# A change to a kernel

A Trainium2 kernel in Tile. Each change is traced through the code before it is run; then its result is given, and at the end why.

## The inputs

From the reference program:

~~~python
D_MODEL = 1024
BATCH = 1
SEQ = 256
DEPTH = 2
MLA_HEADS = 4
MLA_NOPE = 128
MLA_ROPE = 64
MLA_V = 128
MLA_Q_RANK = 384
MLA_KV_RANK = 256
ROPE_THETA = 10000.0
DIFF_HEADS = 4
DIFF_QK = 64
DIFF_V = 2 * DIFF_QK
MIX_WIDTH = MLA_HEADS * MLA_V + DIFF_HEADS * DIFF_V
IN_SIZES = (MLA_Q_RANK, MLA_KV_RANK, MLA_ROPE,
            DIFF_HEADS * 2 * DIFF_QK, DIFF_HEADS * 2 * DIFF_QK, DIFF_HEADS * DIFF_V)
IN_COLS = MLA_Q_RANK + MLA_KV_RANK + MLA_ROPE + 3 * DIFF_HEADS * 2 * DIFF_QK
NUM_BUCKETS = 32
MAX_DISTANCE = 128
D_FF_DENSE = 2816
N_EXPERTS = 8
TOP_K = 2
D_FF_EXPERT = 3584
N_DENSE = (DEPTH + 1) // 2
N_MOE = DEPTH // 2
DN_ALPHA = (2 * DEPTH) ** 0.25
DN_BETA = (8 * DEPTH) ** -0.25
BLOCK_Q = 128
kernel_name = "hybrid_mla_diffattn_deepnorm_moe"
_drawn_inputs = setup_inputs
def setup_inputs(seed: int = 0) -> dict:
    key = jax.random.key(seed)
    ks = jax.random.split(key, 24)
    def nrm(k, shape, scale):
        return jax.random.normal(k, shape, jnp.float32) * scale
    col_scale = jnp.concatenate([jnp.ones((IN_COLS - DIFF_HEADS * DIFF_V,), jnp.float32),
                                 jnp.full((DIFF_HEADS * DIFF_V,), DN_BETA, jnp.float32)])
    return {
        "x": nrm(ks[0], (BATCH, SEQ, D_MODEL), 1.0),
        "rel_bias": nrm(ks[1], (NUM_BUCKETS, DIFF_HEADS), 0.5),
        "w_in": nrm(ks[2], (DEPTH, D_MODEL, IN_COLS), D_MODEL ** -0.5) * col_scale,
        "mla_q_norm": 1.0 + nrm(ks[3], (DEPTH, MLA_Q_RANK), 0.02),
        "mla_kv_norm": 1.0 + nrm(ks[4], (DEPTH, MLA_KV_RANK), 0.02),
        "mla_w_uq": nrm(ks[5], (DEPTH, MLA_Q_RANK, MLA_HEADS * (MLA_NOPE + MLA_ROPE)), MLA_Q_RANK ** -0.5),
        "mla_w_uk": nrm(ks[6], (DEPTH, MLA_KV_RANK, MLA_HEADS * MLA_NOPE), MLA_KV_RANK ** -0.5),
        "mla_w_uv": nrm(ks[7], (DEPTH, MLA_KV_RANK, MLA_HEADS * MLA_V), MLA_KV_RANK ** -0.5 * DN_BETA),
        "diff_lambda": nrm(ks[8], (DEPTH, 4, DIFF_QK), 0.1),
        "diff_norm": 1.0 + nrm(ks[9], (DEPTH, DIFF_V), 0.02),
        "w_o": nrm(ks[10], (DEPTH, MIX_WIDTH, D_MODEL), MIX_WIDTH ** -0.5 * DN_BETA),
        "ln1_g": 1.0 + nrm(ks[11], (DEPTH, D_MODEL), 0.02),
        "ln1_b": nrm(ks[12], (DEPTH, D_MODEL), 0.02),
        "ln2_g": 1.0 + nrm(ks[13], (DEPTH, D_MODEL), 0.02),
        "ln2_b": nrm(ks[14], (DEPTH, D_MODEL), 0.02),
        "ffn_w_gate": nrm(ks[15], (N_DENSE, D_MODEL, D_FF_DENSE), D_MODEL ** -0.5 * DN_BETA),
        "ffn_w_up": nrm(ks[16], (N_DENSE, D_MODEL, D_FF_DENSE), D_MODEL ** -0.5 * DN_BETA),
        "ffn_w_down": nrm(ks[17], (N_DENSE, D_FF_DENSE, D_MODEL), D_FF_DENSE ** -0.5 * DN_BETA),
        "moe_router": nrm(ks[18], (N_MOE, D_MODEL, N_EXPERTS), D_MODEL ** -0.5),
        "moe_w_gate": nrm(ks[19], (N_MOE, N_EXPERTS, D_MODEL, D_FF_EXPERT), D_MODEL ** -0.5 * DN_BETA),
        "moe_w_up": nrm(ks[20], (N_MOE, N_EXPERTS, D_MODEL, D_FF_EXPERT), D_MODEL ** -0.5 * DN_BETA),
        "moe_w_down": nrm(ks[21], (N_MOE, N_EXPERTS, D_FF_EXPERT, D_MODEL), D_FF_EXPERT ** -0.5 * DN_BETA),
    }
def setup_inputs(seed=0):
    import zlib
    import numpy as np
    out = dict(_drawn_inputs(seed))
    spreads = {}
    factors = {'mla_q_norm': 8.0, 'mla_kv_norm': 8.0, 'diff_lambda': 4.604, 'diff_norm': 8.0}
    for name, (base, spread) in spreads.items():
        noise = np.random.default_rng([zlib.crc32(name.encode()), seed]).standard_normal(out[name].shape)
        drawn = base * np.exp(spread * noise) if base else spread * noise
        out[name] = __import__('jax').numpy.asarray(drawn.astype(out[name].dtype))
    for name, factor in factors.items():
        out[name] = (out[name] * factor).astype(out[name].dtype)
    return out
~~~

## The kernel

This version passes the check below. Parts that the changes do not touch are left out, as marked.

~~~python
import math
from contextlib import ExitStack, nullcontext
import numpy as np
import concourse.bass as bass
import concourse.bacc as bacc
import concourse.tile as tile
from concourse import mybir
from concourse.bass_utils import run_bass_kernel_spmd
from concourse.masks import make_identity
F32 = mybir.dt.float32
F32R = mybir.dt.float32r
BF16 = mybir.dt.bfloat16
# ... lines 13 to 16 left out
PSUM = bass.MemoryType.PSUM
DRAM = bass.MemoryType.DRAM
P = 128
S = 256
D = 1024
KD = D // P
# ... lines 23 to 27 left out
E = 8
FE = 3584
RAW, RAW2 = 4, 2
ORDER = [3, 4, 1, 0, 5, 6, 7, 2]
NBUCKET = 32
# ... lines 33 to 39 left out
def constants():
# ... lines 41 to 45 left out
    half = NBUCKET // 2
    nf = np.maximum(n, 1).astype(f)
    large = half + (np.log(nf / f(half)) / f(math.log(MAXDIST / half)) * f(NBUCKET - half)).astype(np.int32)
    bucket = np.where(n < half, n, np.minimum(large, NBUCKET - 1))
# ... lines 50 to 57 left out
    return bass.AP(tensor=ap.tensor, offset=ap.offset, ap=[[0, n]] + [list(d) for d in ap.ap])
class Route:
    def __init__(self, nc, a, pool, n_experts):
        self.nc, self.pool, self.n = nc, pool, n_experts
        gp, dve = nc.gpsimd, nc.vector
        self.rt = pool.tile([P, KD, E], F32, name="rt")
        self.rt_dram = a['moe_router'][0].rearrange("(k p) e -> p k e", p=P)
        self.iota = pool.tile([P, S], F32, name="iota")
        gp.iota(self.iota, pattern=[[1, S]], base=0, channel_multiplier=0, allow_small_or_imprecise_dtypes=True)
        self.oh = pool.tile([P, 2, P], F32, name="oh")
# ... lines 68 to 88 stand in the diff
        n = 0
        for l, r in ((rl, xT[0]), (rh, xT[0]), (rh, xT[1])):
# ... lines 91 to 108 stand in the diff
            lj = lg[:, t].unsqueeze(1).to_broadcast([P, E, E])
            li = lg[:, t].unsqueeze(2).to_broadcast([P, E, E])
            dve.tensor_tensor(cmp[:, t], lj, li, ALU.is_gt)
            dve.tensor_tensor(eq[:, t], lj, li, ALU.is_equal)
            dve.tensor_mul(eq[:, t], eq[:, t], self.low)
            dve.tensor_add(cmp[:, t], cmp[:, t], eq[:, t])
        dve.tensor_reduce(rank.rearrange("p t e -> p (t e)"), cmp.rearrange("p t i j -> p (t i) j"),
                          axis=AX.X, op=ALU.add)
        dve.tensor_scalar(self.maskb, rank, 1.5, None, op0=ALU.is_lt)
        dve.tensor_scalar(self.maskf, rank, 1.5, None, op0=ALU.is_lt)
    def places(self, ps_pool):
        nc, pool, tri, maskb, lg = self.nc, self.pool, self.tri, self.maskb, self.lg
        dve, act, pe = nc.vector, nc.scalar, nc.tensor
        ps = ps_pool.tile([P, 512], F32, name="tr")
        pe.matmul(ps[:, 0:E], tri[:, 0], maskb[:, 0], start=True, stop=True)
        pe.matmul(ps[:, E:2 * E], tri[:, 1], maskb[:, 0], start=True, stop=False)
        pe.matmul(ps[:, E:2 * E], tri[:, 0], maskb[:, 1], start=False, stop=True)
        pe.matmul(ps[:, 2 * E:3 * E], tri[:, 1], maskb[:, 0], start=True, stop=False)
        pe.matmul(ps[:, 2 * E:3 * E], tri[:, 1], maskb[:, 1], start=False, stop=True)
        self.pos = pool.tile([P, 2, E], F32, name="pos")
# ... lines 129 to 135 stand in the diff
            act.activation(gate[:, t], lg[:, t], AF.Exp, bias=nv[:, t:t + 1])
        dve.tensor_mul(gate, gate, self.maskf)
        dve.tensor_reduce(nv[:, 2:], gate, axis=AX.X, op=ALU.add)
        dve.reciprocal(nv[:, 2:], nv[:, 2:])
        for t in range(2):
            dve.tensor_scalar(gate[:, t], gate[:, t], nv[:, 2 + t:3 + t], None, op0=ALU.mult)
    def onehot(self, e, off):
        for t in range(2):
            self.nc.vector.tensor_scalar(self.oh[:, t], self.iota[:, off:off + P], self.pos[:, t, e:e + 1],
                                         self.maskf[:, t, e:e + 1], op0=ALU.is_equal, op1=ALU.mult)
        return self.oh
    def counts(self):
        return [self.nc.values_load(self.cnti[0:1, e:e + 1], min_val=0, max_val=S) for e in range(self.n)]
def body(ctx, nc, tc, a, out, n_experts=E):
    sync, act, dve, pool, pe = nc.sync, nc.scalar, nc.vector, nc.gpsimd, nc.tensor
    const = ctx.enter_context(tc.tile_pool(name="const", bufs=1))
    raw = ctx.enter_context(tc.tile_pool(name="raw", bufs=RAW))
    dram = ctx.enter_context(tc.tile_pool(name="dram", bufs=1, space=DRAM))
    ident = const.tile([P, P], F32, name="ident")
    make_identity(nc, ident)
    neghalf = const.tile([P, 8], F32, name="neghalf")
    pool.memset(neghalf, -0.5)
    x_sb = const.tile([P, 2, D], F32, name="x_sb")
    def load(ap, src):
        sync.dma_start(ap, src)
        return ap
    def piece(src, parts=1):
        k, n = src.shape[1], src.shape[2]
        t = raw.tile([P, 4096], F32, name="piece")
        v = t[:, :k * n].rearrange("p (a b) -> p a b", b=n)
        for i in range(parts):
            ks = slice(i * k // parts, (i + 1) * k // parts)
            load(v[:, ks], src[:, ks])
# ... lines 169 to 171 left out
    ps_acc = ctx.enter_context(tc.tile_pool(name="ps_acc", bufs=4, space=PSUM))
    ps_mm = ctx.enter_context(tc.tile_pool(name="ps_mm", bufs=2, space=PSUM))
    ps_tr = ctx.enter_context(tc.tile_pool(name="ps_tr", bufs=2, space=PSUM))
    hd = const.tile([P, 2, 512], F32, name="hd")
    route = Route(nc, a, const, n_experts)
    attn = ExitStack()
    units = attn.enter_context(tc.tile_pool(name="units", bufs=1))
    pre = attn.enter_context(tc.tile_pool(name="pre", bufs=1))
    with tc.tile_pool(name="split", bufs=4, side="right") as sp, \
            tc.tile_pool(name="work", bufs=1, side="right") as wk:
# ... lines 182 to 206 left out
        def bias_tables():
            tabp = ps_tr.tile([P, 512], F32, name="tr")
# ... lines 209 to 217 left out
        def bias_flipped(shifted):
# ... lines 219 to 222 left out
            for hp in range(2):
                fl = ps_tr.tile([P, 512], F32, name="tr")
# ... lines 225 to 227 left out
            lam = wk.tile([P, DEPTH, 2], F32, name="ss")
# ... lines 229 to 239 left out
        def split_into(h, lo, src, late=False):
            hi = act.activation(h, src, AF.Copy)
            with tc.issue_after(norm[-1].ins) if late and norm else nullcontext():
                return hi, dve.tensor_sub(lo, src, h.bitcast(F32))
        def split(src):
            k, n = src.shape[1], src.shape[2]
            h = sp.tile([P, 1024], F32R, name="wh")
            lo = sp.tile([P, 1024], F32R, name="wl")
            hv = h[:, :k * n].rearrange("p (a b) -> p a b", b=n)
            lv = lo[:, :k * n].rearrange("p (a b) -> p a b", b=n)
            split_into(hv, lv, src, late=True)
            return hv, lv
        def early_split(src, hp, hn, lp, ln):
            k, n = src.shape[1], src.shape[2]
            pair = [p_.tile([P, 1024], F32, name=x).rearrange("p (a b) -> p a b", b=n).bitcast(F32R)
                    for p_, x in ((hp, hn), (lp, ln))]
            split_into(*pair, src)
            return pair
        UNITS = ["qT", "kT", "v", "L0", "L1a", "L1b", "cq", "rk"]
        def unit(name):
            return units.tile([P, 1024], F32, name=name)
        def split_units(srcs):
            out_ = []
            for i, src in enumerate(srcs):
                pair = [unit(UNITS[2 * i + j])[:, :].rearrange("p (a b) -> p a b", b=src.shape[2]).bitcast(F32R)
                        for j in range(2)]
                split_into(*pair, src)
                out_.append(tuple(pair))
            return out_
        def mm3(ps, lt, rt, start, stop):
            pe.matmul(ps, lt[1], rt[0], start=start, stop=False)
            pe.matmul(ps, lt[0], rt[0], start=False, stop=False)
            pe.matmul(ps, lt[0], rt[1], start=False, stop=stop)
        def products(parts):
            for ps, lt, rt, start, stop in parts:
                pe.matmul(ps, lt[0], rt[0], start=start, stop=False)
                pe.matmul(ps, lt[0], rt[1], start=False, stop=False)
            for ps, lt, rt, start, stop in parts:
                pe.matmul(ps, lt[1], rt[0], start=False, stop=stop)
        def at(pair, *idx):
            return tuple(p[idx] for p in pair)
        ALL = slice(None)
        TS = [slice(t * P, (t + 1) * P) for t in range(2)]
        xT = [wk.tile([P, 2, KD, P], F32R, name=n) for n in ("xTh", "xTl")]
        mT = xT
        def to_xT(t, ps_pool=ps_tr, tag="tr"):
            for q in range(2):
                tp = ps_pool.tile([P, 512], F32, name=tag)
                for j in range(4):
                    k = 4 * q + j
                    pe.transpose(tp[:, j * P:(j + 1) * P], x_sb[:, t, k * P:(k + 1) * P], ident)
                last = split_into(*at(xT, ALL, t, slice(4 * q, 4 * q + 4)), tp.rearrange("p (k n) -> p k n", k=4))
            return last
        def power(dst, src, n):
            pool.tensor_tensor(dst, src, neghalf[:, :n], ALU.pow)
        def gain_bias(g, b, l):
            gt = wk.tile([P, D], F32, name="ln_g")
            bt = wk.tile([P, D], F32, name="ln_b")
# ... lines 298 to 300 left out
        def layer_norm(t, gb, src):
            st = wk.tile([P, 2, 6], F32, name="st", bufs=2)
            for hf in range(2):
                z = x_sb[:, t, hf * 512:(hf + 1) * 512]
                dve.scalar_tensor_tensor(z, z, ALPHA, src[hf], op0=ALU.mult, op1=ALU.add)
                dve.bn_stats(st[:, hf], z)
            mv = wk.tile([P, 2], F32, name="mv", bufs=2)
            rs = wk.tile([P, 1], F32, name="rs", bufs=2)
# ... lines 309 to 311 left out
            for hf in range(2):
                hs = slice(hf * 512, (hf + 1) * 512)
                z = x_sb[:, t, hs]
                dve.scalar_tensor_tensor(z, z, mv[:, 0:1], gb[0][:, hs], op0=ALU.subtract, op1=ALU.mult)
                last = dve.scalar_tensor_tensor(z, z, rs, gb[1][:, hs], op0=ALU.mult, op1=ALU.add)
            return last
        def proj_T(pc, n, evac):
            for m in range(n):
                w = split(pc[:, :, m * P:(m + 1) * P])
                ps = ps_mm.tile([P, 512], F32, name="mm")
                for k in range(KD):
                    mm3(ps[:, :S], at(w, ALL, k), at(xT, ALL, ALL, k), k == 0, k == KD - 1)
                evac(m, ps[:, :S])
        def proj(pc, lT, kt, evac):
            ks, n = pc.shape[1], pc.shape[2]
            pss = [ps_acc.tile([P, 512], F32, name="acc") for _ in range(2)]
            for k0 in range(0, ks, 2):
                kn = min(2, ks - k0)
                w = split(pc[:, k0:k0 + kn])
                for k in range(k0, k0 + kn):
                    for t in range(2):
                        mm3(pss[t][:, :n], at(lT, ALL, t, kt + k), at(w, ALL, k - k0), k == 0, k == ks - 1)
# ... lines 334 to 339 left out
        def out_proj(pss, lT, w, wk0, k, t, first, last):
            for hf in range(2):
                mm3(pss[t][hf], at(lT, ALL, t, k), at(w, ALL, wk0, slice(hf * 512, (hf + 1) * 512)), first, last)
        def mixer(l, begin):
# ... lines 344 to 358 left out
            slabs = [pdv[:, k:k + 2] for k in range(0, KD, 2)]
            ps = [ps_mm.tile([P, 512], F32, name="mm") for _ in range(2)]
            def values(t, k):
                return ps[t], at(xT, ALL, t, k), at(wdv[k // 2], ALL, k % 2), k == 0, k == KD - 1
            if l == 0:
# ... lines 364 to 367 left out
                for k in range(KD):
                    for t in range(2):
                        mm3(*values(t, k))
            else:
                wdv = split_units(slabs)
                for t in range(2):
                    begin(t)
                    products([values(t, k) for k in range(KD)])
# ... lines 376 to 382 left out
            ss = wk.tile([P, 4], F32, name="ss")
# ... lines 384 to 386 left out
            def rotate(dst, src, t, n):
                c = rope[:, t, 0].unsqueeze(1).to_broadcast([P, n, 32])
                s = rope[:, t, 1].unsqueeze(1).to_broadcast([P, n, 32])
                tmp = pre.tile([P, 4, 2, 32], F32, name="ropet")
# ... lines 391 to 404 left out
            proj(pcq, xT, 0, square_sum(0, cq, QR))
            wuk = early_split(puk, wk, "ln_g", wk, "ln_b")
# ... lines 407 to 414 left out
            for t in range(2):
                dve.tensor_scalar(cq[:, t], raw_c[t], ss[:, t:t + 1], None, op0=ALU.mult)
                dve.tensor_scalar(ck[:, t, :KVR], raw_c[2 + t][:, :KVR], ss[:, 2 + t:3 + t], None, op0=ALU.mult)
                for j0, n, src, g in ((0, 3, cq, gq), (3, 2, ck, gkv)):
                    tp = ps_tr.tile([P, 512], F32, name="tr")
                    for j in range(n):
                        pe.transpose(tp[:, j * P:(j + 1) * P], src[:, t, j * P:(j + 1) * P], ident)
# ... lines 422 to 428 left out
                tp = ps_tr.tile([P, 512], F32, name="tr")
                pe.transpose(tp[:, :P], krr[:, t].rearrange("p a b -> p (a b)"), ident)
# ... lines 431 to 434 left out
            def transposed(src, dst, i):
                for kt in range(i + 1):
                    tp = ps_tr.tile([P, 512], F32, name="tr")
                    for h in range(HEADS):
                        pe.transpose(tp[:, h * P:(h + 1) * P], src[:, h, kt * P:(kt + 1) * P], ident)
                    act.activation(dst[kt][:, :, TS[i]], tp.rearrange("p (h n) -> p h n", h=HEADS), AF.Copy)
            def softmax(L):
                nm = wk.tile([P, 4], F32, name="nm", bufs=4)
                sm = wk.tile([P, 4], F32, name="sm", bufs=4)
# ... lines 444 to 449 left out
            for i in range(2):
# ... lines 451 to 457 left out
                for hp in range(2):
                    pss = [bank(2 * hp) for _ in range(2)]
                    for hh in range(2):
                        for c in range(2):
                            h, cs = 2 * hp + hh, slice(c * 64, (c + 1) * 64)
# ... lines 463 to 471 left out
                for h in range(HEADS):
                    hs = slice(h, h + 1)
                    dve.tensor_scalar(L[1][:, h], L[1][:, h], s1[:, hs], None, op0=ALU.mult)
                    dve.scalar_tensor_tensor(L[0][:, h], L[0][:, h], s0[:, hs], L[1][:, h],
# ... lines 476 to 480 left out
            for h in range(HEADS):
                w = split(puq[:, :, h * 192:h * 192 + P])
# ... lines 483 to 491 left out
            for t in range(2):
# ... lines 493 to 498 left out
                tp = ps_tr.tile([P, 512], F32, name="tr")
                for j in range(2):
                    pe.transpose(tp[:, j * P:(j + 1) * P],
                                 qr[:, 2 * j:2 * j + 2].rearrange("p h d -> p (h d)"), ident)
                dve.tensor_copy(qrT[:, :, TS[t]], tp[:, :S].rearrange("p (j n) -> p j n", j=2))
            for h in range(HEADS):
                hs = slice(h * P, (h + 1) * P)
                ps = bank(h)
                for k in range(2):
                    mm3(ps[:, :S], at(wuk, ALL, k, hs), at(cT, ALL, ALL, 3 + k), k == 0, k == 1)
# ... lines 509 to 515 left out
            for i in range(2):
                transposed(diff_L[i][0], aT, i)
                ps = ps_acc.tile([P, 512], F32, name="acc")
                for h in range(HEADS):
                    hs = slice(h * P, (h + 1) * P)
                    for kt in range(i + 1):
                        pe.matmul(ps[:, hs], aT[kt][:, h, TS[i]], dv[:, kt, hs], start=kt == 0, stop=kt == i)
                o = pre.tile([P, HEADS, P], F32, name="do")
                pv = ps.rearrange("p (h d) -> p h d", h=HEADS)
                sq = wk.tile([P, 4], F32, name="sq", bufs=2)
# ... lines 526 to 531 left out
                tp = ps_tr.tile([P, 512], F32, name="tr")
                for h in range(HEADS):
                    pe.transpose(tp[:, h * P:(h + 1) * P], o[:, h], ident)
# ... lines 535 to 539 left out
            for i in range(2):
# ... lines 541 to 544 left out
                for hp in range(2):
# ... lines 546 to 549 left out
                    for hh in range(2):
                        rs = slice(hh * 64, (hh + 1) * 64)
# ... lines 552 to 564 left out
            def latent_values(i):
                ps = ps_mm.tile([P, 512], F32, name="mm")
                for h in range(HEADS):
                    hs = slice(h * P, (h + 1) * P)
                    for kt in range(i + 1):
                        pe.matmul(ps[:, hs], v[:, kt, hs], aT[kt][:, h, TS[i]], start=kt == 0, stop=kt == i)
                split_into(*at(mT, ALL, i, slice(0, 4)), ps.rearrange("p (h n) -> p h n", h=HEADS))
            for k in range(4):
                w = split(pwo[1][:, k:k + 1])
# ... lines 574 to 579 left out
            w = [split(pwo[0][:, k:k + 1]) for k in range(4)]
# ... lines 581 to 587 left out
        def dense_ffn(l, begin):
# ... lines 589 to 593 left out
            for c0, cn in chunks:
                cs = slice(c0 * P, (c0 + cn) * P)
                pc = [piece(w[:, :, cs]) for w in (wg, wu)]
                pd = piece(wd[:, c0:c0 + cn])
                hT = [pre.tile([P, 2, 4, P], F32, name=f"aT{j}").bitcast(F32R) for j in range(2)]
                if c0 == 0:
                    w = split_units([p_[:, k:k + 4] for p_ in pc for k in (0, 4)])
                    pst = [[p_.tile([P, 512], F32, name=n) for _ in range(2)] for p_, n in ((ps_mm, "mm"), (ps_acc, "acc"))]
                    for t in range(2):
                        begin(t)
                        ps = pst[t]
                        products([(ps[m][:, :S], at(xT, ALL, t, k), at(w[2 * m + k // 4], ALL, k % 4),
                                   k == 0, k == KD - 1) for m in range(2) for k in range(KD)])
                    for t in range(2):
                        ps = pst[t]
                        sg = wk.tile([P, S], F32, name="sg", bufs=2)
                        act.activation(sg, ps[0][:, :S], AF.Silu)
                        dve.tensor_mul(sg, sg, ps[1][:, :S])
                        tp = ps_tr.tile([P, 512], F32, name="tr")
                        for j in range(2):
                            pe.transpose(tp[:, j * P:(j + 1) * P], sg[:, j * P:(j + 1) * P], ident)
                        split_into(*at(hT, ALL, t, slice(0, 2)), tp[:, :S].rearrange("p (j n) -> p j n", j=2))
                    pss = [[ps_acc.tile([P, 512], F32, name="acc") for _ in range(2)] for _ in range(2)]
                else:
                    for j in range(cn):
                        ps = ps_mm.tile([P, 512], F32, name="mm")
                        for m in range(2):
                            w = split(pc[m][:, :, j * P:(j + 1) * P])
                            for k in range(KD):
                                mm3(ps[:, m * S:(m + 1) * S], at(w, ALL, k), at(xT, ALL, ALL, k), k == 0, k == KD - 1)
                        sg = wk.tile([P, S], F32, name="sg", bufs=2)
                        act.activation(sg, ps[:, :S], AF.Silu)
                        dve.tensor_mul(sg, sg, ps[:, S:])
                        split_into(*at(hT, ALL, ALL, j), sg.rearrange("p (t n) -> p t n", t=2))
                if c0 + cn < nf:
                    for j in range(cn):
                        w = split(pd[:, j:j + 1])
                        for t in range(2):
                            out_proj(pss, hT, w, 0, j, t, c0 + j == 0, False)
                else:
                    w = [split(pd[:, j:j + 1]) for j in range(cn)]
                    for t in range(2):
                        for j in range(cn):
                            out_proj(pss, hT, w[j], 0, j, t, False, j == cn - 1)
# ... lines 638 to 643 left out
        route.fetch()
        begin = mixer(1, begin)
        attn.close()
        raw2 = ctx.enter_context(tc.tile_pool(name="raw2", bufs=RAW2))
        gate = ExitStack()
        units = gate.enter_context(tc.tile_pool(name="gate", bufs=1))
        w0 = []
        for n in ('moe_w_gate', 'moe_w_up'):
            w0.append(piece(rows(a[n][0, ORDER[0]])[:, :, :512], 2))
        w0[0] = split_units([w0[0][:, k:k + 2] for k in range(0, KD, 2)])
# ... lines 654 to 660 stand in the diff
        for t in range(2):
            ps = [(ps_acc if t else ps_mm).tile([P, 512], F32, name="acc" if t else "mm") for _ in range(2)]
            for m in range(2):
                products([(ps[m], at(xT, ALL, t, k), at(w0[m][k // 2], ALL, k % 2), k == 0, k == KD - 1)
                          for k in range(KD)])
            act.activation(hd[:, t], ps[0], AF.Silu)
            dve.tensor_mul(hd[:, t], hd[:, t], ps[1])
        gate.close()
        raw3 = ctx.enter_context(tc.tile_pool(name="raw3", bufs=2))
    moe(ctx, nc, tc, a, out, (raw, raw2, raw3), x_sb, hd, route, ident, neghalf, (ps_acc, ps_mm, ps_tr), n_experts)
def moe(ctx, nc, tc, a, out, raws, x_sb, hd, route, ident, neghalf, psums, n_experts):
    sync, act, dve, pool, pe = nc.sync, nc.scalar, nc.vector, nc.gpsimd, nc.tensor
    ps_acc, ps_mm, ps_tr = psums
    mk = ctx.enter_context(tc.tile_pool(name="mpick", bufs=2))
    sp = ctx.enter_context(tc.tile_pool(name="msplit", bufs=3))
    mc = ctx.enter_context(tc.tile_pool(name="mconst", bufs=1))
    wk = ctx.enter_context(tc.tile_pool(name="mwork", bufs=2))
    def split_into(h, lo, src):
        act.activation(h, src, AF.Copy)
        dve.tensor_sub(lo, src, h.bitcast(F32))
    acc = mc.tile([P, 2, D], F32, name="acc")
    iota, iota4, pos, gate = route.iota, route.iota4, route.pos, route.gate
    cnt = route.counts()
    NC = FE // 512
    def picked(src, oh, j0, n=P):
        tp = ps_tr.tile([P, 512], F32, name="tr")
        for j in range(4):
            for t in range(2):
                pe.matmul(tp[:, j * n:(j + 1) * n], src[:, t, (j0 + j) * P:(j0 + j + 1) * P], oh[:, t, :n],
                          start=t == 0, stop=t == 1)
        return tp
# ... lines 692 to 698 stand in the diff
                              op0=ALU.is_equal, op1=ALU.mult)
            pe.transpose(tp[:, t * P:(t + 1) * P], so[:, t], ident)
        act.activation(sc, tp[:, :S], AF.Copy)
    xg = [mc.tile([P, KD, P], F32R, name=n) for n in ("xgh", "xgl")]
    xg2 = mc.tile([P, KD, P], F32, name="xg2")
    h2 = mc.tile([P, 512], F32, name="h2")
    hT2 = mc.tile([P, 512], F32, name="hT2")
    def prepare(e, sc):
        oh = route.oh if e == ORDER[0] else route.onehot(e, 0)
        for q in range(2):
            ks = slice(4 * q, 4 * q + 4)
            split_into(xg[0][:, ks], xg[1][:, ks], slots(picked(x_sb, oh, 4 * q)))
        if e == ORDER[0]:
            act.activation(hT2, picked(hd, oh, 0), AF.Copy)
# ... lines 713 to 718 stand in the diff
        hv = h.rearrange("p (a b) -> p a b", b=n)
        lv = lo.rearrange("p (a b) -> p a b", b=n)
        split_into(hv, lv, src)
        return hv, lv
    def mm3(ps, lt, rt, start, stop):
        pe.matmul(ps, lt[1], rt[0], start=start, stop=False)
        pe.matmul(ps, lt[0], rt[0], start=False, stop=False)
        pe.matmul(ps, lt[0], rt[1], start=False, stop=stop)
    HS = [slice(0, 512), slice(512, D)]
    class Many:
        spare = (ps_acc, "acc")
        def __init__(self, e, first):
            self.y = [ps_acc.tile([P, 512], F32, name="acc") for m in range(2)]
            if first:
                self.hT = self.parts(hT2)
        def parts(self, tp):
            hT = [wk.tile([P, 512], F32R, name=n, bufs=1) for n in ("hTh", "hTl")]
            split_into(hT[0], hT[1], tp)
# ... lines 737 to 757 stand in the diff
            pass
        def turned(self):
            tp = ps_tr.tile([P, 512], F32, name="tr")
            for j in range(4):
                pe.transpose(tp[:, j * P:(j + 1) * P], self.h[:, j * P:(j + 1) * P], ident)
# ... lines 763 to 769 stand in the diff
                if j % 2:
                    free(j // 2)
        def end(self, total):
            act.activation(hd[:, 0], self.y[0], AF.Copy)
            dve.tensor_copy(hd[:, 1], self.y[1])
    class Few:
        spare = (ps_acc, "acc")
        def __init__(self, e, first):
            self.xg = xg2[:, :, :64]
            dve.tensor_add(self.xg, *(x[:, :, :64].bitcast(F32) for x in xg))
            self.y = ps_acc.tile([P, 512], F32, name="acc")
            self.hT = slots(hT2)[:, :, :64]
        def pair(self, ps, lt, rts, start, stop):
            for g in range(2):
# ... lines 784 to 802 stand in the diff
            tp = ps_tr.tile([P, 512], F32, name="tr")
            for j in range(4):
                pe.transpose(tp[:, j * 64:(j + 1) * 64], self.h[:64, j * P:(j + 1) * P], ident[:64, :64])
            act.activation(self.hT, slots(tp, 64), AF.Copy)
# ... lines 807 to 813 stand in the diff
        def end(self, total):
            pool.memset(hd[64:], 0.0)
            act.activation(hd[:64, 0], self.y[:64], AF.Copy)
            dve.tensor_copy(hd[:64, 1], self.y[64:])
    class More(Many):
        n = P
        spare = (ps_tr, "tr")
        def __init__(self, e, first):
            Many.__init__(self, e, first)
            self.e, self.first = e, first
            self.y2 = [ps_acc.tile([P, 512], F32, name="acc") for m in range(2)]
            self.todo = True
        def pick2(self):
            self.todo = False
            oh = route.onehot(self.e, P)
            if self.first:
                act.activation(hT2[:, :4 * self.n], picked(hd, oh, 0, self.n)[:, :4 * self.n], AF.Copy)
            for q in range(2):
                act.activation(xg2[:, 4 * q:4 * q + 4, :self.n], slots(picked(x_sb, oh, 4 * q, self.n), self.n),
# ... lines 833 to 839 stand in the diff
            else:
                dve.tensor_mul(h2, h2, self.ps)
        def more(self, c, m, w, k0):
            if k0 == 0:
                if self.todo:
                    self.pick2()
                elif m == 0:
                    self.turned2()
                self.ps = ps_tr.tile([P, 512], F32, name="tr")
            self.products2(w, k0)
            if k0 + 4 == KD:
                self.act2(m)
        def turned2(self):
            tp = ps_tr.tile([P, 512], F32, name="tr")
            for j in range(4):
                pe.transpose(tp[:, j * P:(j + 1) * P], h2[:, j * P:(j + 1) * P], ident)
            act.activation(hT2, tp, AF.Copy)
        def last2(self):
            self.turned2()
            self.back = xg2.rearrange("p k n -> p (k n)").rearrange("p (h n) -> p h n", h=2)
            self.sc2 = route.oh.rearrange("p t n -> p (t n)")
            weights_back(self.e, self.places, self.sc2)
# ... lines 862 to 868 stand in the diff
            self.down2(c, w)
            if c == NC - 1:
                act.activation(self.back[:, 0], self.y2[0], AF.Copy)
                dve.tensor_copy(self.back[:, 1], self.y2[1])
            Many.down(self, c, w, free)
        def end(self, total):
            scatter(self.sc2, self.back, total)
            Many.end(self, total)
    class Some(More):
        n = 32
        places = iota4.rearrange("p a b -> p (a b)")
        def products2(self, w, k0):
# ... lines 881 to 887 stand in the diff
            dve.tensor_add(b, b, self.ps[:64, :256])
            if m == 0:
                act.activation(a, b, AF.Silu)
            else:
                dve.tensor_mul(a, a, b)
        def turned2(self):
            tp = ps_tr.tile([P, 512], F32, name="tr")
            for b in range(2):
                pe.transpose(tp[:, b * 64:(b + 1) * 64], h2[:64, b * P:(b + 1) * P], ident[:64, :64])
            act.activation(hT2[:, :P].rearrange("p (a b n) -> p a b n", a=2, b=2),
                           tp[:, :P].rearrange("p (b a n) -> p a b n", a=2, b=2), AF.Copy)
# ... lines 899 to 905 stand in the diff
            for hf in range(2):
                ps = total[t][hf] if total else ps_tr.tile([P, 512], F32, name="tr")
                pe.matmul(ps, sc[:, t * P:(t + 1) * P], y[:, hf], start=not total, stop=last or not total)
                if not total:
                    o = acc[:, t, HS[hf]]
                    dve.tensor_add(o, o, ps)
# ... lines 912 to 935 stand in the diff
                if c > c0:
                    wy.turned()
                if c == 0:
                    scatter(before)
            wy.up(c, [view(place[u]) for u in us], between, lambda m, half: done(us[m], half))
            if c:
                wy.down(c - 1, view(place[i, c, 2]), lambda half: done((i, c, 2), half))
        if after is not None:
            prepare(ORDER[i + 1], after)
        wy.turned()
        wy.last2()
        total = None
        if after is None:
            total = [[p_.tile([P, 512], F32, name=n) for hf in range(2)] for p_, n in ((ps_mm, "mm"), wy.spare)]
# ... lines 950 to 956 stand in the diff
        wy.down(NC - 1, view(place[i, NC, 2]), lambda half: done((i, NC, 2), half))
        wy.end(total)
        if after is None:
            scatter(mine, hd, total, True)
            last_norm(total, gb)
    def last_norm(z, gb):
        o = out.rearrange("o (t p) d -> p (o t) d", p=P)
        sums = wk.tile([P, 8], F32, name="sums", bufs=1)
        for t in range(2):
            mv = wk.tile([P, 2], F32, name="mv")
            rs = wk.tile([P, 1], F32, name="rs")
            if t == 0:
                st = wk.tile([P, 2, 6], F32, name="st")
                for hf in range(2):
                    dve.bn_stats(st[:, hf], z[t][hf])
                dve.bn_aggr(mv, st)
                dve.tensor_scalar(mv[:, 1:2], mv[:, 1:2], 1e-5, None, op0=ALU.add)
            else:
                for hf in range(2):
                    act.activation(hd[:, hf], z[t][hf], AF.Copy, scale=-1.0 / (32 * D), accum_out=sums[:, hf:hf + 1])
                act.activation(sums[:, 2:3], sums[:, 0:1], AF.Identity, bias=sums[:, 1:2])
                act.activation(mv[:, 0:1], sums[:, 2:3], AF.Copy, scale=-32.0)
                for hf in range(2):
                    act.activation(hd[:, hf], z[t][hf], AF.Square, scale=1.0 / 32, bias=sums[:, 2:3],
                                   accum_out=sums[:, 4 + hf:5 + hf])
                pool.tensor_tensor(mv[:, 1:2], sums[:, 4:5], sums[:, 5:6], ALU.add)
                pool.tensor_scalar(mv[:, 1:2], mv[:, 1:2], 1e-5, None, op0=ALU.add)
            pool.tensor_tensor(rs, mv[:, 1:2], neghalf[:, :1], ALU.pow)
            for hf in range(2):
                v = acc[:, t, HS[hf]]
                dve.scalar_tensor_tensor(v, z[t][hf], mv[:, 0:1], gb[0][:, HS[hf]], op0=ALU.subtract, op1=ALU.mult)
# ... lines 988 to 1001 stand in the diff
            with tc.If(cnt[e] > P) as c128:
                with tc.If(cnt[e] > P + 32) as c160:
                    expert(i, More, before, after, mine)
                with c160.Else():
                    expert(i, Some, before, after, mine)
            with c128.Else():
                expert(i, Many, before, after, mine)
        with c64.Else():
            expert(i, Few, before, after, mine)
        before, mine = mine, after
def kernel(**inputs):
# ... lines 1013 to 1018 left out
    out = nc.dram_tensor("out_0_dram", (1, S, D), F32, kind="ExternalOutput").ap()
    with tile.TileContext(nc) as tc, ExitStack() as ctx:
        body(ctx, nc, tc, aps, out)
    r = run_bass_kernel_spmd(nc, [arrays], core_ids=[0])
    return r.results[0]["out_0_dram"]
~~~

## The check

Each version is built for the chip and then run in the instruction-level simulator with its race detector on. The run must end, and the outputs must be finite and agree with the reference within bounds. A version can fail by a data race, a semaphore race, a deadlock, NaN or inf, wrong values, a read of memory that it has not written, or a refusal by the build. The simulator fills memory that was never written with NaN and refuses most reads of bytes that still belong to an earlier tile. Tile gives a tile its slot at its first write; tiles of one tag take their slots in the order in which the code first writes them, while other ready work may be reordered; a deadlock over slots is found when the kernel is built.

## Change 1, to the kernel above

~~~diff
--- before.py
+++ after.py
@@ -68,21 +68,21 @@
         self.iota4 = pool.tile([P, 4, 32], F32, name="iota4")
         gp.iota(self.iota4, pattern=[[0, 4], [1, 32]], base=P, channel_multiplier=0,
                 allow_small_or_imprecise_dtypes=True)
-        self.tri = pool.tile([P, 2, P], BF16, name="tri")
+    def fetch(self):
+        self.nc.gpsimd.dma_start(self.rt, self.rt_dram)
+    def logits(self, ps_pool, xT, ident, tmp):
+        nc, gp, self.tmp = self.nc, self.nc.gpsimd, tmp
+        dve, act, pe = nc.vector, nc.scalar, nc.tensor
+        self.tri = tmp.tile([P, 2, P], BF16, name="tri")
         gp.memset(self.tri, 1.0)
         gp.affine_select(out=self.tri[:, 0], in_=self.tri[:, 0], compare_op=ALU.is_gt, fill=0.0, base=0,
                          pattern=[[1, P]], channel_multiplier=-1)
-        self.low = pool.tile([P, E, E], F32, name="low")
+        self.low = tmp.tile([P, E, E], F32, name="low")
         gp.memset(self.low, 1.0)
         gp.affine_select(out=self.low, in_=self.low, compare_op=ALU.is_gt, fill=0.0, base=0,
                          pattern=[[1, E], [-1, E]], channel_multiplier=0)
-    def fetch(self):
-        self.nc.gpsimd.dma_start(self.rt, self.rt_dram)
-    def logits(self, ps_pool, xT, ident):
-        nc, pool = self.nc, self.pool
-        dve, act, pe = nc.vector, nc.scalar, nc.tensor
-        rh = pool.tile([P, KD, E], F32R, name="rth")
-        rl = pool.tile([P, KD, E], F32R, name="rtl")
+        rh = tmp.tile([P, KD, E], F32R, name="rth")
+        rl = tmp.tile([P, KD, E], F32R, name="rtl")
         act.activation(rh, self.rt, AF.Copy)
         dve.tensor_sub(rl, self.rt, rh.bitcast(F32))
         ps = ps_pool.tile([P, 512], F32, name="tr")
@@ -91,18 +91,18 @@
             for k in range(KD):
                 pe.matmul(ps[:E, :S], l[:, k], r[:, :, k], start=n == 0, stop=n == 3 * KD - 1)
                 n += 1
-        lt = pool.tile([E, S], F32, name="lt")
+        lt = tmp.tile([E, S], F32, name="lt")
         dve.tensor_copy(lt, ps[:E, :S])
         tp = ps_pool.tile([P, 512], F32, name="tr")
         for t in range(2):
             pe.transpose(tp[:, t * E:(t + 1) * E], lt[:, t * P:(t + 1) * P], ident[:E, :E])
-        self.lg = pool.tile([P, 2, E], F32, name="lg")
+        self.lg = tmp.tile([P, 2, E], F32, name="lg")
         dve.tensor_copy(self.lg.rearrange("p t e -> p (t e)"), tp[:, :2 * E])
     def choose(self):
         pool, dve, lg = self.pool, self.nc.vector, self.lg
-        cmp = pool.tile([P, 2, E, E], F32, name="cmp")
-        eq = pool.tile([P, 2, E, E], F32, name="eq")
-        rank = pool.tile([P, 2, E], F32, name="rank")
+        cmp = self.tmp.tile([P, 2, E, E], F32, name="cmp")
+        eq = self.tmp.tile([P, 2, E, E], F32, name="eq")
+        rank = self.tmp.tile([P, 2, E], F32, name="rank")
         self.maskf = pool.tile([P, 2, E], F32, name="maskf")
         self.maskb = pool.tile([P, 2, E], BF16, name="maskb")
         for t in range(2):
@@ -129,7 +129,7 @@
         dve.tensor_copy(self.pos.rearrange("p t e -> p (t e)"), ps[:, :2 * E])
         self.cnti = pool.tile([P, E], I32, name="cnti")
         dve.tensor_copy(self.cnti, ps[:, 2 * E:3 * E])
-        nv = pool.tile([P, 4], F32, name="nv")
+        nv = self.tmp.tile([P, 4], F32, name="nv")
         self.gate = gate = pool.tile([P, 2, E], F32, name="gate")
         dve.tensor_reduce(nv[:, :2], lg, axis=AX.X, op=ALU.max, negate=True)
         for t in range(2):
@@ -654,7 +654,7 @@
         begin(0)
         w0[1] = [split(w0[1][:, k:k + 2]) for k in range(0, KD, 2)]
         begin(1)
-        route.logits(ps_tr, xT, ident)
+        route.logits(ps_tr, xT, ident, units)
         route.choose()
         route.places(ps_tr)
         route.onehot(ORDER[0], 0)
@@ -692,7 +692,7 @@
     def slots(tp, n=P):
         return tp[:, :4 * n].rearrange("p (k n) -> p k n", k=4)
     def weights_back(e, places, sc):
-        so = mk.tile([P, 2, P], F32, name="so", bufs=1)
+        so = route.oh
         tp = ps_tr.tile([P, 512], F32, name="tr")
         for t in range(2):
             dve.tensor_scalar(so[:, t], places, pos[:, t, e:e + 1], gate[:, t, e:e + 1],
@@ -713,6 +713,7 @@
         weights_back(e, iota[:, :P], sc)
     raw, raw2, raw3 = raws
     pieces = [pool_.tile([P, 4096], F32, name="piece") for pool_ in (raw, raw, raw2, raw2, raw, raw, raw3, raw3)]
+    halves = [p_[:, n * 2048:(n + 1) * 2048] for p_ in pieces for n in range(2)] + [mc.tile([P, 2048], F32, name="half")]
     def split(src, n):
         h = sp.tile([P, 1024], F32R, name="wh")
         lo = sp.tile([P, 1024], F32R, name="wl")
@@ -737,21 +738,19 @@
             return hT
         def up(self, c, w, between, free):
             ps = [ps_mm.tile([P, 512], F32, name="mm") for m in range(2)]
-            sg = wk.tile([P, 512], F32, name="sg", bufs=1)
-            h = wk.tile([P, 512], F32, name="h", bufs=1)
             for m in range(2):
                 for k0 in range(0, KD, 2):
-                    s = split(w[m][:, k0:k0 + 2], 512)
+                    s = split(w[m][k0 // 4][:, k0 % 4:k0 % 4 + 2], 512)
                     for k in range(k0, k0 + 2):
                         mm3(ps[m], [x[:, k] for x in xg], [x[:, k - k0] for x in s], k == 0, k == KD - 1)
                     if k0 % 4 == 2:
-                        self.more(c, m, w[m], k0 - 2)
+                        self.more(c, m, w[m][k0 // 4], k0 - 2)
                         free(m, k0 // 4)
                 if m == 0:
-                    act.activation(sg, ps[0], AF.Silu)
                     between()
-            dve.tensor_mul(h, sg, ps[1])
-            self.h = h
+                    self.h = wk.tile([P, 512], F32, name="h", bufs=1)
+                    act.activation(self.h, ps[0], AF.Silu)
+            dve.tensor_mul(self.h, self.h, ps[1])
         def more(self, c, m, w, k0):
             pass
         def last2(self):
@@ -763,7 +762,7 @@
             self.hT = self.parts(tp)
         def down(self, c, w, free):
             for j in range(4):
-                s = split(w[:, j:j + 1], D)
+                s = split(w[j // 2][:, j % 2:j % 2 + 1], D)
                 for hf in range(2):
                     mm3(self.y[hf], [x[:, j * P:(j + 1) * P] for x in self.hT], [x[:, 0, HS[hf]] for x in s],
                         c == 0 and j == 0, c == NC - 1 and j == 3)
@@ -784,19 +783,17 @@
                 self.last = pe.matmul(ps[64 * g:64 * g + 64], lt, rts[g], start=start, stop=stop)
         def up(self, c, w, between, free):
             ps = ps_mm.tile([P, 512], F32, name="mm")
-            sg = wk.tile([P, 512], F32, name="sg", bufs=1)
-            h = wk.tile([P, 512], F32, name="h", bufs=1)
             for k in range(KD):
-                self.pair(ps, self.xg[:, k], [w[m][:, k] for m in range(2)], k == 0, k == KD - 1)
+                self.pair(ps, self.xg[:, k], [w[m][k // 4][:, k % 4] for m in range(2)], k == 0, k == KD - 1)
                 if k == 3:
                     between()
                 if k == 3:
                     free(0, 0)
             for u in ((0, 1), (1, 0), (1, 1)):
                 free(*u)
-            act.activation(sg[:64], ps[:64], AF.Silu)
-            dve.tensor_mul(h[:64], sg[:64], ps[64:])
-            self.h = h
+            self.h = wk.tile([P, 512], F32, name="h", bufs=1)
+            act.activation(self.h[:64], ps[:64], AF.Silu)
+            dve.tensor_mul(self.h[:64], self.h[:64], ps[64:])
         def last2(self):
             pass
         def turned(self):
@@ -807,7 +804,7 @@
         def down(self, c, w, free):
             with tc.issue_after(self.last.ins):
                 for j in range(4):
-                    self.pair(self.y, self.hT[:, j], [w[:, j, hs] for hs in HS],
+                    self.pair(self.y, self.hT[:, j], [w[j // 2][:, j % 2, hs] for hs in HS],
                               c == 0 and j == 0, c == NC - 1 and j == 3)
                     if j % 2:
                         free(j // 2)
@@ -833,7 +830,7 @@
                                AF.Copy)
         def products2(self, w, k0):
             for k in range(k0, k0 + 4):
-                pe.matmul(self.ps, xg2[:, k], w[:, k], start=k == 0, stop=k == KD - 1)
+                pe.matmul(self.ps, xg2[:, k], w[:, k - k0], start=k == 0, stop=k == KD - 1)
         def act2(self, m):
             if m == 0:
                 act.activation(h2, self.ps, AF.Silu)
@@ -862,7 +859,7 @@
         def down2(self, c, w):
             for hf in range(2):
                 for j in range(4):
-                    pe.matmul(self.y2[hf], hT2[:, j * P:(j + 1) * P], w[:, j, HS[hf]],
+                    pe.matmul(self.y2[hf], hT2[:, j * P:(j + 1) * P], w[j // 2][:, j % 2, HS[hf]],
                               start=c == 0 and j == 0, stop=c == NC - 1 and j == 3)
         places = iota[:, P:]
         def down(self, c, w, free):
@@ -881,7 +878,7 @@
             for k in range(k0, k0 + 4, 2):
                 for g in range(4):
                     pe.matmul(self.ps[32 * g:32 * g + 32, :256], xg2[:, k + g // 2, :32],
-                              w[:, k + g // 2, g % 2 * 256:g % 2 * 256 + 256], start=k == 0, stop=k == KD - 2)
+                              w[:, k - k0 + g // 2, g % 2 * 256:g % 2 * 256 + 256], start=k == 0, stop=k == KD - 2)
         def act2(self, m):
             a, b = h2[:64, :256], h2[:64, 256:]
             act.activation(b, self.ps[64:, :256], AF.Copy)
@@ -899,7 +896,7 @@
         def down2(self, c, w):
             for hf in range(2):
                 for j in range(4):
-                    pe.matmul(self.y2[hf][32 * j:32 * j + 32], hT2[:, 32 * j:32 * j + 32], w[:, j, HS[hf]],
+                    pe.matmul(self.y2[hf][32 * j:32 * j + 32], hT2[:, 32 * j:32 * j + 32], w[j // 2][:, j % 2, HS[hf]],
                               start=c == 0, stop=c == NC - 1)
     def scatter(sc, y=hd, total=None, last=False):
         for t in range(2):
@@ -912,24 +909,26 @@
     flow = [(i, c, m) for i in range(n_experts) for c in range(0 if i else 1, NC + 1) for m in range(3)
             if (m < 2 and c < NC) or (m == 2 and c)]
     place = {u: g for g, u in enumerate(flow)}
-    def fetch(g, half):
+    def fetch(q):
+        g, half = q // 2, q % 2
         if g >= len(flow):
             return
         i, c, m = flow[g]
         w = a[('moe_w_gate', 'moe_w_up', 'moe_w_down')[m]][0, ORDER[i]].rearrange("(k p) n -> p k n", p=P)
         src = w[:, :, c * 512:(c + 1) * 512] if m < 2 else w[:, 4 * c - 4:4 * c]
         k, parts = src.shape[1] // 2, 2 if g + 1 == len(flow) else 1
-        v = view(g)
+        v = view(g)[half]
         for p in range(parts):
-            ks = slice(half * k + p * k // parts, half * k + (p + 1) * k // parts)
-            sync.dma_start(v[:, ks], src[:, ks])
+            ks = slice(p * k // parts, (p + 1) * k // parts)
+            sync.dma_start(v[:, ks], src[:, half * k + ks.start:half * k + ks.stop])
     def view(g):
-        return pieces[g % len(pieces)].rearrange("p (a b) -> p a b", b=512 if flow[g][2] < 2 else D)
+        return [halves[q % len(halves)].rearrange("p (a b) -> p a b", b=512 if flow[g][2] < 2 else D)
+                for q in (2 * g, 2 * g + 1)]
     def expert(i, way, before, after, mine):
         c0 = 0 if i else 1
         wy = way(ORDER[i], i == 0)
         def done(u, half):
-            fetch(place[u] + len(pieces), half)
+            fetch(2 * place[u] + half + len(halves))
         for c in range(c0, NC):
             us = [(i, c, 0), (i, c, 1)]
             def between():
@@ -950,7 +949,7 @@
             for t in range(2):
                 for hf in range(2):
                     pe.matmul(total[t][hf], ident, acc[:, t, HS[hf]], start=True, stop=False)
-            free = pieces[place[i, NC - 1, 0] % len(pieces)]
+            free = halves[2 * place[i, NC - 1, 0] % len(halves)]
             gb = [free[:, m * D:(m + 1) * D] for m in range(2)]
             for v, n in zip(gb, ('ln2_g', 'ln2_b')):
                 sync.dma_start(v, bcast(a[n][1]))
@@ -988,14 +987,13 @@
                 dve.scalar_tensor_tensor(v, v, rs, gb[1][:, HS[hf]], op0=ALU.mult, op1=ALU.add)
                 sync.dma_start(o[:, t, HS[hf]], v)
     def room():
-        return mk.tile([P, S], F32, name="sc", bufs=3)
+        return mk.tile([P, S], F32, name="sc")
     mine, before = room(), None
     prepare(ORDER[0], mine)
     for t in range(2):
         act.activation(acc[:, t], x_sb[:, t], AF.Copy, scale=ALPHA)
-    for g in range(len(pieces)):
-        for half in range(2):
-            fetch(g, half)
+    for q in range(len(halves)):
+        fetch(q)
     for i, e in enumerate(ORDER):
         after = room() if i + 1 < n_experts else None
         with tc.If(cnt[e] > 64) as c64:
~~~

### Trace

1. The diff, hunk by hunk.
   - `Route.__init__`, `logits`, `choose`, `places`: `tri`, `low`, `rth`, `rtl`, `lt`, `lg`, `cmp`, `eq`, `rank`, `nv` move from the pool `const` to `tmp`. The call passes `units`, which is then the pool `gate`.
   - `weights_back`: `so` is now `route.oh` instead of its own tile.
   - `halves`: 17 half slots of [P, 2048], 16 cut from `pieces` and one new tile `half` in `mconst`.
   - `Many.up`, `Few.up`: `sg` goes away, and `h` is created after `between()` and multiplied in place.
   - `down`, `products2`, `down2` (More and Some): weight indices become half plus offset.
   - `fetch`, `view`, `done`: the ring is indexed by `q = 2g + half`, modulo 17.
   - `free` for the last gain and bias: a half instead of a piece.
   - `room()`: tag `sc` goes from 3 slots to the pool's 2 (`mpick`, bufs=2).
   - The first fetches: `q` from 0 to 16.

2. Do the moved Route tiles outlive `gate.close()`? `tri`, `lg`, `rank` and `nv` are read only in `logits`, `choose` and `places`, all called before the products and before `gate.close()`. `moe` takes `iota`, `iota4`, `pos`, `gate`, `cnti` and `oh`, and `onehot` reads `maskf`; all stay in `const`. `self.tri` and `self.low` are written in `logits`, before `choose` and `places` read them. `self.tmp` is set there too. The names inside `gate` (`qT`, `kT`, and so on) do not meet the new ones. No early read arises.

3. Does `route.oh` as `so` destroy something still needed? In `prepare`, `picked(x_sb, oh, ...)`, and for the first expert `picked(hd, oh, 0)`, come before `weights_back(e, iota[:, :P], sc)`. The DVE write then waits for those PE reads as a write-after-read in Tile's tracking. `pick2` recomputes `oh = route.onehot(self.e, P)` itself.
   In `last2`, `sc2` is also a view of `route.oh`, so `so` and `sc` share bytes. The two transposes read `so` into `tp`, and only then does `act.activation(sc, tp[:, :S], AF.Copy)` overwrite it; the copy needs both transposes through `tp`. After that `sc2` must last until `scatter(self.sc2, ...)` in `end`. `prepare` for the next expert stands before `last2`, so nothing rewrites it between. The aliasing is sound.

4. Ring arithmetic. `done(u, half)` fetches `2 * place[u] + half + 17`, which is in the same slot modulo 17 as the half just consumed. Trips:
   - q=0 freed gives q=17, slot 0: g=8, half 1.
   - q=16 (g=8, half 0) sits in the new tile; freed, it brings q=33 to slot 16.
   - Near the end, g at or above `len(flow)` returns before `view(g)` is called.
   For m<2, `src` is [P, 8, 512], k=4, and the destination half is [P, 4, 512]. For m=2, k=2 and the half is [P, 2, 1024]. With `parts` 2 in the last unit and k=2, the slices are 0:1 and 1:2, with the source offset by `half * k`. Shapes agree.
   Does every half get freed? Many frees (m,0) at k0=2 and (m,1) at k0=6; Few frees all four; each `down` frees 0 and 1. All do.

5. Weight indices. `w[m][k0 // 4][:, k0 % 4:k0 % 4 + 2]` for k0=0, 2, 4, 6 takes half 0 rows 0:2 and 2:4, then half 1 likewise. `more` gets `w[m][k0 // 4]` with k0-2 = 0 or 4, so `w[:, k - k0]` runs 0 to 3. In Some, `k - k0 + g // 2` reaches 2+1=3. `w[j // 2][:, j % 2]` covers rows 0 to 3. All are in bounds.

6. `h` with one slot. `between()` calls `turned()`, which transposes the old `self.h`; only after it comes the new tile, first written by the Silu. The release of the old `h` needs only those transposes, which precede it. In Few, `h[:64]` is written and `h[:64]` is read. The multiply has one SBUF and one PSUM input, and the Trainium skill's PSUM page allows one PSUM tensor input to VectorE. This closes.

7. Last gains: slot of q = 2·place[7,6,0]. That unit is len-4, so q+17 lies past the flow and nothing refills it. `free` has 2048 columns, enough for two of D=1024. Closed.

8. Space in the MoE phase, bytes per partition, from printed tiles.
   - raw, raw2, raw3: 131072.
   - msplit: 3·8192 = 24576.
   - mconst: 8192 + 8192 + 4096 + 2048 + 2048 + 8192 = 32768.
   - mpick: 2048.
   - mwork: 2048 + 4096 + 32 + 64 + 64 + 128 = 6432.
   - const: 512 + 32 + 8192 + 4096 + 256 + 1024 + 512 + 1024 + 64 + 32 + 64 + 32 + 64 = 15904.
   The sum is 212800. The SBUF page of the Trainium skill gives about 208 KiB usable, 212992. It fits, very narrowly, as printed; constants on left-out lines cannot be counted.

9. `room()` with two slots. Is the third `sc` ever needed together with the first? At i=1, `before`=sc0, `mine`=sc1, `after`=sc2. In one straight branch, `scatter(before)` at c=0 precedes `prepare(ORDER[i + 1], after)`, so two slots look enough.
   But `expert(1, ...)` is traced four times: More, Some, Many, Few, in that order, under `tc.If` and `Else`. All four use the same tile objects. sc2's first write, `act.activation(sc, tp[:, :S], AF.Copy)`, stands in the More branch. sc0 is still read by `scatter(before)` in Some, Many and Few, traced later.

10. Does sc0's slot come free before that write? Slots are held by sc0 and sc1; sc1 is `mine`, read at i=2. A tile's release depends on all its accessors, and sc0's include the reads in the three later branches. Each conditional block is scheduled as a unit, so the Else blocks cannot be scheduled inside or ahead of the If block that waits. The More block needs the release, the release needs the Else blocks, and they follow the More block: a cycle.
    With bufs=3, sc2 had its own slot at i=1, and sc3 at i=2 took sc0's, released after all of expert 1's branches. The third slot covered exactly this.
    At i=0 the second slot serves sc1, so the first trouble is i=1.

11. Are other tiles caught the same way? `h`, `hTh`, `wh` and the PSUM tiles are created anew within each branch and last read there. `half` is one static tile. Only `sc` crosses branches.

12. Weighing: indexing, aliasing and lifetimes close, and space is very tight but fits as printed. The two-slot `sc` makes a slot cycle at the second expert on every schedule, expected to be found while the kernel is built. The remaining doubt is how releases behave across alternative branches and the unseen constants. The forecast is a deadlock over slots.

Verdict before the run: it deadlocks (chance of passing: 27 in 100).

### Result

The version deadlocked.

~~~text
DeadlockException: Deadlock detected!
Tile sc_8429 (needed by I-8430, BassTileConditionalBlock from kernel.py::999) is waiting for a slot of tag 'sc' (without tag= or offset=, a tile's tag is its name) of pool 'mpick' (bufs=2); all of that tag's slots are held by sc_4682, sc_4740.
If the tiles on a line above must be live at the same time, raise bufs= for their tag or give some of them another tag.
  line 1018, in kernel: with tile.TileContext(nc) as tc, ExitStack() as ctx:
~~~

## Trying a fix

Steps 9 and 10 found it: sc_8429 is the third tile, and sc_4682 and sc_4740 hold both slots of 'sc' in mpick. The changed line is `room()`. Two buffers allocated once supply alternation by data order without a third slot, which the space total lacks.

~~~diff
--- before.py
+++ after.py
@@ -987,7 +987,6 @@
                 dve.scalar_tensor_tensor(v, v, rs, gb[1][:, HS[hf]], op0=ALU.mult, op1=ALU.add)
                 sync.dma_start(o[:, t, HS[hf]], v)
-    def room():
-        return mk.tile([P, S], F32, name="sc")
-    mine, before = room(), None
+    rooms = [mk.tile([P, S], F32, name="sc") for _ in range(2)]
+    mine, before = rooms[0], None
     prepare(ORDER[0], mine)
     for t in range(2):
@@ -996,5 +995,5 @@
         fetch(q)
     for i, e in enumerate(ORDER):
-        after = room() if i + 1 < n_experts else None
+        after = rooms[(i + 1) % 2] if i + 1 < n_experts else None
         with tc.If(cnt[e] > 64) as c64:
             with tc.If(cnt[e] > P) as c128:
~~~

Only two tiles of tag `sc` exist, so no later tile waits for a release. From the second expert on, `before` and `after` are one buffer, and each branch calls `scatter(before)` before `prepare` rewrites it. `xg` is already reused across branches in this way. The space total stays at 212800 bytes, just below the limit, with left-out constants uncounted. That margin, or another fault hidden by the deadlock, is the remaining risk; a pass is likely. Chance of passing: 84 in 100.

The patched version passed the check.

The pass confirms that two fixed buffers remove the wait for a slot and that the whole fits the build; it was not run on a chip. The patch cures the fault and gives up no part of the change. One correction: "From the second expert on, `before` and `after` are one buffer" fails at i=7, where `after` is None. Restoring `bufs=3` would exceed the limit by more than 800 bytes.

## Why change 1 failed

The deciding rule comes from the language's description of `If`: everything inside a conditional is scheduled as one unit. The outer `with tc.If(cnt[e] > 64) as c64:` therefore has to hold every slot that it needs before it starts. Inside it, `scatter(before)` reads the oldest tile and `prepare(ORDER[i + 1], after)` first writes a new one, so the oldest cannot be released in time. The tile in `mine` is still read for the next expert.

The earlier kernel's third slot gave the new tile a place of its own. With two fixed tiles no release is needed: the rewriting only has to follow the read within each branch, and the code has them in that order.

On a chip. The build stops while the instructions are being ordered, so no program exists and nothing reaches a chip.

The trace in hindsight. The forecast was right. Steps 9 and 10 decided it: tag, expert and slot shortage match the message. Step 10's cycle, to which the try's cause refers, is drawn wrongly: "The More block needs the release, the release needs the Else blocks, and they follow the More block". The message names one conditional block, and line 999 counts to the outer `tc.If(cnt[e] > 64)`, which together with its `Else` contains all four branches. The block therefore waits on reads inside itself, and step 9's "two slots look enough" in one straight branch fails for the same reason: a lone branch in that block would also need three. Step 11's "Only `sc` crosses branches" is too wide: the two tiles of `xg` are also written in a branch of one expert and read in a branch of the next, but they are allocated once and wait for no slot.

The space sum recounts to 212800, just within about 208 KiB. It rested on unseen constants; the patched version keeps the same 2048 bytes of `sc` and the ring and aliasing changes, which settles those doubts for the check.

To carry over. When a change lowers `bufs` for a tile that is requested before a Tile conditional and first written inside it, count as live together at least every tile of that tag that the block reads or writes and that is also written before the outermost conditional block or read after it, plus those already written and read later by work that has to follow the block, whatever the order inside it. `h`, with its one slot, is first written and last read inside a branch, and one slot serves it here.
